# A change to a kernel

A Trainium2 kernel in raw Bass. Each change is traced through the code before it is run; then its result is given, and at the end why.

## The inputs

From the reference program:

~~~python
D_MODEL = 2048
BATCH = 1
SEQ = 256
DEPTH = 1
BLOCK = 128
N_BRANCH = 4
BRANCH_W = D_MODEL // 4
A_HEADS = 4
A_HD = BRANCH_W // (2 * A_HEADS)
B_WIDTH = BRANCH_W
B_BLOCKS = 8
B_CONV = 4
B_C = 8.0
C_HEADS = 4
C_HD = BRANCH_W // C_HEADS
D_HEADS = 8
D_KV = 2
D_GROUP = D_HEADS // D_KV
D_HD = BRANCH_W // D_HEADS
WINDOW = 128
D_FF = -(-8 * D_MODEL // (3 * 256)) * 256
IN_SIZES = (
    2 * A_HEADS * A_HD, 2 * A_HEADS * A_HD, 2 * A_HEADS * A_HD,
    B_WIDTH, B_WIDTH,
    C_HEADS * C_HD, C_HEADS * C_HD, C_HEADS * C_HD, C_HEADS,
    D_HEADS * D_HD, D_KV * D_HD, D_KV * D_HD,
    N_BRANCH * D_MODEL,
)
IN_COLS = sum(IN_SIZES)
RMS_EPS = 1e-6
NEG_INF = -1e30
HEAD_DIM = 128
N_MEM = 256
GRID_W = 64
DIL_PAIRS = ((128, 1), (512, 4), (2048, 16))
A_HEADS_PER_GROUP = 2
A_HEADS_2 = A_HEADS_PER_GROUP * len(DIL_PAIRS)
A_BLOCK = 64
B_Q_HEADS = 6
B_KV_HEADS = 2
B_QBLOCK = 128
ROPE_THETA = 10000.0
N_BRANCH_2 = 3
REL_BUCKETS = 32
REL_MAX_DIST = 1024
def setup_inputs(seed=0):
    out = dict(first_inputs(seed))
    for name, value in second_inputs(seed + 1).items():
        if name != "x":
            out[name + "_2"] = value
    return out
def setup_inputs(seed=0):
    import zlib
    import numpy as np
    out = dict(_drawn_inputs(seed))
    spreads = {}
    factors = {'b_gate': 8.0,
     'diff_lk1': 3.684,
     'diff_lq2': 3.863,
     'diff_subln': 5.655,
     'lru_ba': 8.0,
     'lru_bx': 8.0,
     'swa_sinks': 8.0,
     'norm_ffn': 3.802,
     'g_mix_2': 5.373,
     'g_qa_2': 8.0,
     'g_ka_2': 8.0,
     'g_qb_2': 8.0,
     'g_kb_2': 8.0,
     'g_mem_2': 8.0,
     'g_qc_2': 8.0,
     'g_kc_2': 8.0,
     'g_ffn_2': 8.0}
    for name, (base, spread) in spreads.items():
        noise = np.random.default_rng([zlib.crc32(name.encode()), seed]).standard_normal(out[name].shape)
        drawn = base * np.exp(spread * noise) if base else spread * noise
        out[name] = jnp.asarray(drawn.astype(out[name].dtype))
    for name, factor in factors.items():
        out[name] = (out[name] * factor).astype(out[name].dtype)
    return out
~~~

## The kernel

This version passes the check below. Parts that the changes do not touch are left out, as marked.

~~~python
import math
from contextlib import ExitStack
import numpy as np
import concourse.bass as bass
from concourse import mybir
F32 = mybir.dt.float32
F32R = mybir.dt.float32r
BF16 = mybir.dt.bfloat16
ALU = mybir.AluOpType
ACT = mybir.ActivationFunctionType
AX = mybir.AxisListType.X
P = 128
SEQ = 256
D = 2048
KT = D // P
BW = 512
NB = D // BW
D_FF = 5632
FF_PARTS = (6, 5)
CHUNK_KT = 4
HALF_KT = 2
RAW_SLOTS, PART_SLOTS = 3, 4
AHEAD = 3
EPS = 1e-6
LAM_INIT = 0.8 - 0.6 * math.exp(0.0)
MASKED = -1e30
KB = 1024
SPANS = ((0, P), (P, 3 * P))
class Block:
    def __init__(self, label, name, b, k0, kn, cols, left, fm=0, frees=1):
        self.label, self.name, self.b, self.k0, self.kn, self.cols = label, name, b, k0, kn, cols
        self.left, self.fm, self.frees = left, fm, frees
def stream_plan():
    full = lambda label, name, b, left, **kw: Block(label, name, b, 0, KT, BW, left, **kw)
    plan = [full(f"keep{b}", "w_in", b, "u", fm=0 if b == 4 else 4) for b in range(5)]
# ... lines 36 to 42 left out
    def ffn(mark, gate, up, down, left):
        blocks, block = [], 0
        for part, n in enumerate(FF_PARTS):
            for b in range(block, block + n):
                blocks += [full(f"{mark}gate{b}", gate, b, left), full(f"{mark}up{b}", up, b, left)]
            blocks += [Block(f"{mark}down{part}{j}", down, j, 4 * block, 4 * n, BW, f"{mark}hidden{part}")
                       for j in range(NB)]
            block += n
        return blocks
# ... lines 52 to 54 left out
    for n, (y, tiles) in enumerate((("y_cross", 4), ("y_gqa", 6), ("y_dil", 2))):
# ... lines 56 to 65 left out
        self.chunks, self.halves, self.last_half = [], [], []
# ... lines 67 to 79 left out
    def __getitem__(self, label):
        return self.blocks[self.at[label]]
class Lanes:
    def __init__(self):
        self.movers, self.tasks, self.made, self.took = [], [], {}, []
# ... lines 85 to 99 left out
    def active(self, name):
        return any(piece[0] == name for lane in (self.movers, self.tasks) for piece in lane)
    def finish(self, name):
        while self.active(name):
            self.step()
    def mover(self, name, part):
        self.movers.append([name, part, 0, 0])
    def task(self, name, part):
        self.tasks.append([name, part, 0, 0])
    def soon(self, name, part, at=0):
        self.tasks.insert(at, [name, part, 0, 0])
    def wrote(self, left, tiles):
        for k in tiles:
            self.made[left, k] = self.made.get((left, k), 0) + 1
    def until(self, left, k):
        while self.made.get((left, k), 0) < parts_of(left):
            assert self.movers or self.tasks, (left, k)
            self.step()
    def drain(self):
        while self.movers or self.tasks:
            self.step()
class Steps:
    def __init__(self, *names, head=()):
        self.names, self.head = names, head
    def __call__(self, name, i=0):
        if name in self.head:
            return self.head.index(name) + 1
        return len(self.head) + i * len(self.names) + self.names.index(name) + 1
LOG1P = tuple(f"log{i}" for i in range(14))
LRU_DVE = Steps("half_bias0", "half_bias1", "neg", "e", *LOG1P, "floor", "soft", "rate",
# ... lines 130 to 132 left out
LRU_ACT = Steps("e", "gate0", "gate1", "gate2", "gate3", "exp", "tanh_half", "tanh", "root", "gelu_tanh", "y_hi")
DIFF_PE = Steps("scores0", "scores1", "turn", "av", "turn_y")
DIFF_DVE = Steps("logits0", "max0", "logits1", "max1", "inv0", "inv1", "inv_lam", "p0", "p", "copy", "normed", "y_lo",
                 head=("prod0", "sum0", "prod1", "sum1", "lam_diff", "lam", "gain"))
DIFF_ACT = Steps("exp0", "exp1", "copy", "y_hi", head=("lam",))
WIN_PE = Steps("scores0", "turn0", "scores1", "turn1", "av")
WIN_DVE = Steps("logits0", "max0", "floor0", "sum0", "inv0", "copy0", "logits1", "max1", "floor1", "sum1", "inv1",
                "copy1", "y_lo", head=("neg_sink",))
WIN_ACT = Steps("exp0", "sink0", "p0", "exp1", "sink1", "p1", "y_hi")
FOX_PE = Steps("scores", "turn", "av", head=("turn_cf",))
FOX_DVE = Steps("max", "inv", "copy", "y_lo", head=("f", "neg", "e", *LOG1P, "floor", "log", "sums", "terms"))
FOX_ACT = Steps("exp", "p", "y_hi", head=("e",))
DENSE_PE = Steps("scores", "turn", "av")
DENSE_DVE = Steps("max", "inv", "y_lo")
DENSE_ACT = Steps("exp", "p", "copy", "y_hi")
DIL_PE = Steps("scores0", "scores1", "scores2", "turn0", "turn1", "av")
DIL_DVE = Steps("add0", "add1", "add2", "max", "inv", "p", "y_lo")
DIL_ACT = Steps("exp", "copy0", "copy1", "y_hi")
ROTATE = Steps("lo_a", "lo_b", "lo", "hi_a", "hi_b", "hi")
HEAD_RUNS = {"kc": [("kc", 0, 0, 4)], "qc": [("qc", 0, 0, 4)], "qb": [("qb", 0, 0, 4)],
             "kb": [("qb", 4, 0, 2), ("kb", 0, 2, 4)], "a0": [("qa", 0, 0, 4)],
             "a1": [("qa", 4, 0, 2), ("ka", 0, 2, 4)], "a2": [("ka", 2, 0, 4)]}
HEADS = tuple(HEAD_RUNS)
BLOCK_HEADS = {"mem0": "kc", "in2_0": "qc", "in2_1": "qb", "in2_2": "kb", "in2_5": "a0", "in2_6": "a1",
               "in2_7": "a2"}
def parts_of(left):
    return 1 if left in ("y_lru", "y_diff", "y_win", "y_fox", "y_cross", "y_gqa") else 2
def walk(plan, lanes, stream, evacuate, part):
    def mover(name, *args):
        lanes.mover(name, part(name.split(":")[0], *args))
    def task(name, *args):
        lanes.task(name, part(name.split(":")[0], *args))
    def soon(name, *args, at=0):
        lanes.soon(name, part(name.split(":")[0], *args), at)
# ... lines 167 to 181 left out
    def residual(blocks, kind, left=None, gain=None):
        for j, name in enumerate(blocks):
            b = plan[name]
            stream(b)
            evacuate(kind, b, j)
            if left:
                soon(f"row_squares:{name}", b, j, left)
                mover(f"resid_move:{name}", b, j, left, gain)
    def ffn(mark, left, gain):
        block = 0
        for half, n in enumerate(FF_PARTS):
# ... lines 193 to 253 left out
class Memory:
    def __init__(self, nc, ctx):
        self.nc = nc
        self.at = (nc.sbuf_base + 31) // 32 * 32
        x, raw = self.region(16 * KB), self.region(RAW_SLOTS * 8 * KB)
        hi, lo = self.region(PART_SLOTS * 4 * KB), self.region(PART_SLOTS * 4 * KB)
        u, r, q = self.region(32 * KB), self.region(48 * KB), self.region(48 * KB)
        spot = self.spot
        self.resid = spot("resid", x, 0, [2, D])
        self.raw = spot("raw", raw, 0, [RAW_SLOTS, CHUNK_KT * BW])
# ... lines 264 to 267 left out
        self.gains, self.lru_cols = self.small("gains", [6, KT]), self.small("lru_cols", [8, 4])
# ... lines 269 to 278 left out
        self.left = {}
        for name, base, kb, tiles in (("u", u, 0, KT), ("v", u, 0, KT), ("u2", u, 0, KT), ("v2", u, 0, KT),
                                      ("m", r, 0, KT), ("m2", r, 0, KT), ("f1hidden0", r, 0, 24),
                                      ("f1hidden1", r, 0, 24), ("f2hidden0", r, 0, 24), ("f2hidden1", r, 0, 24),
                                      ("mem", q, 8, KT), ("y_lru", q, 24, 4), ("y_diff", q, 32, 4),
                                      ("y_win", q, 40, 4), ("y_fox", r, 40, 4), ("y_cross", q, 36, 4),
                                      ("y_gqa", q, 24, 6), ("y_dil", q, 44, 2)):
# ... lines 286 to 302 left out
                                               spot("drive", q, 12, [4, SEQ]))
        self.work, self.work2, self.xc = (spot("lru_work", q, 16, [4, SEQ]), spot("lru_work2", q, 20, [4, SEQ]),
                                          spot("xc", q, 24, [4, SEQ]))
        self.gate = [spot(f"gate{i}", q, 4 * i, [2, BW]) for i in range(2)]
        self.mixed = spot("mixed", q, 8, [2, D])
        self.silu = [spot(f"silu{i}", q, 4 * i, [2, BW]) for i in range(2)]
        self.mem_in = [spot(f"mem_in{i}", q, 40 + 2 * i, [BW]) for i in range(2)]
        self.onehots, self.bias_rows = spot("onehots", q, 44, [BW]), spot("bias_rows", q, 46, [BW])
        self.final_row = [spot(f"final_row{i}", q, 40 + 2 * i, [BW]) for i in range(2)]
        self.dest = {"qa": spot("qaT", r, 0, [6, SEQ]), "ka": spot("kaT", r, 6, [6, SEQ]),
                     "qb": spot("qbT", r, 18, [6, SEQ]), "kb": spot("kbT", r, 24, [2, SEQ]),
                     "qc": spot("qcT", r, 28, [4, SEQ]), "kc": spot("kcT", r, 32, [4, SEQ])}
        self.va, self.vb, self.vc = (spot("va", r, 12, [2, 6 * P]), spot("vb", r, 26, [2, 2 * P]),
# ... lines 316 to 331 left out
        self.squares = {"v": col(8), "u2": col(8), "v2": col(8), "mem": col(8)}
# ... lines 333 to 335 left out
        self.gain12, self.q_gain = col(16), col(4)
# ... lines 337 to 340 left out
        self.acc = [ctx.enter_context(nc.psum_tensor(f"acc{i}", [P, 2, BW], F32)) for i in range(2)]
        self.bank = [ctx.enter_context(nc.psum_tensor(f"misc{i}", [P, BW], F32)) for i in range(4)]
    def region(self, size):
        self.at += size
        return self.at - size
    def spot(self, name, base, kb, shape, dtype=F32):
        return self.nc.alloc_sbuf_tensor_at(name, [P, *shape], dtype, offset=base + int(kb * KB))
    def small(self, name, shape, dtype=F32):
        size = int(np.prod(shape)) * (4 if dtype != BF16 else 2)
        return self.spot(name, self.region((size + 31) // 32 * 32), 0, shape, dtype)
    def columns(self, n):
        self.used_stats += n
        assert self.used_stats <= 192
        return self.stats[:, self.used_stats - n:self.used_stats]
    def stage_of(self, heads, t):
        return self.stage_m[t] if heads == "kc" else self.stage[t]
    def gain(self, which, k):
        return self.gain12[:, k:k + 1] if which == "12" else self.gains[:, which, k:k + 1]
SEMAPHORES = (
    "ident_landed", "gains_landed", "consts_landed", "filled", "act_warm",
    *(f"x_landed{t}{j}" for t in range(2) for j in range(NB)), *(f"raw_landed{i}" for i in range(RAW_SLOTS)),
    "w_hi_done", "w_lo_done", "half_read", "acc_freed0", "acc_freed1",
    "tile_turned", "tile_hi", "tile_lo", "row_total", "row_root", "pool_scaled",
    "x_squares", "diag_done", "rows_summed", "rows_copied", "cf_copied",
    "lru_dve", "lru_pe", "lru_act", "lam_landed", "diff_pe", "diff_dve", "diff_act", "diff_squares", "diff_root",
    "win_pe", "win_dve", "win_act", "fox_pe", "fox_dve", "fox_act",
    "bias_landed0", "bias_landed1", "gate_tanh", "mixed_added", "ffn_tanh", "ffn_scales", "v_squares", "u2_squares", "v2_squares",
    "mem_landed0", "mem_landed1", "mem_squares", "gain12_done", "q_gain_done",
    "spread_done", "onehots_landed", "bias_row_summed", "bias_row_copied", "bias_row_stored",
    "final_row_landed0", "final_row_landed1", "normed", "norm_squares", "rope_landed",
    "head_squares", "head_root", "head_scaled", "rotate",
    "cross_pe", "cross_dve", "cross_act", "gqa_pe", "gqa_dve", "gqa_act",
    "skew_landed0", "skew_landed1", "dil_pe", "dil_dve", "dil_act", "token0_done", "tokens_stored",
)
def tile(view, j):
    return view[:, j * P:(j + 1) * P]
def columns_of(view, j):
    return view[:, j * BW:(j + 1) * BW]
def sync_program(e, m, s, plan, dram, out):
    def load_chunk(c):
        name, b, k, n, cols = plan.chunks[c]
        if c >= RAW_SLOTS:
            e.wait_ge(s["w_lo_done"], plan.last_half[c - RAW_SLOTS] + 1)
        e.dma_start(m.raw[:, c % RAW_SLOTS, 0:n * cols], dram[name][b, :, k * cols:(k + n) * cols]).then_inc(
            s[f"raw_landed{c % RAW_SLOTS}"], 16)
    for j in range(NB):
        for t in range(2):
            e.dma_start(columns_of(m.resid[:, t, :], j), columns_of(dram["x"][t], j)).then_inc(s[f"x_landed{t}{j}"], 16)
        if j < RAW_SLOTS:
            load_chunk(j)
    for c in range(RAW_SLOTS, len(plan.chunks)):
        load_chunk(c)
    for j in range(NB):
        b = plan[f"f2down1{j}"]
        e.wait_ge(s["token0_done"], j + 1)
        e.dma_start(columns_of(out[0], j), columns_of(m.resid[:, 0, :], j)).then_inc(s["tokens_stored"], 16)
        e.wait_ge(s[f"acc_freed{b.slot}"], b.after)
        e.dma_start(columns_of(out[1], j), columns_of(m.resid[:, 1, :], j)).then_inc(s["tokens_stored"], 16)
    e.wait_ge(s["tokens_stored"], 16 * 2 * NB)
def pool_program(e, m, s, dram):
    scaled = [0]
    def inverse_root(o, squares, n, done):
        scaled[0] += 1
        e.tensor_scalar(o, squares, 1.0 / n, EPS, ALU.mult, ALU.add).then_inc(s["pool_scaled"], 1)
        e.wait_ge(s["pool_scaled"], scaled[0])
        e.tensor_tensor(o, o, m.minus_half[:, 0:o.shape[1]], ALU.pow).then_inc(s[done], 1)
    def row_root(n, o):
        e.wait_ge(s["row_total"], n + 1)
        inverse_root(o, m.totals[n], D, "row_root")
    def head_roots(i):
        for t in range(2):
            e.wait_ge(s["head_squares"], 4 * (2 * i + t + 1))
            inverse_root(m.head_ss[t], m.head_ss[t], P, "head_root")
# ... lines 414 to 419 left out
    for name, to in (("c_diag_mask", m.diag_mask[:, :]), ("c_dist_a", m.dist_a[:, :]), ("c_dist_d", m.dist_d[:, :]),
# ... lines 421 to 423 left out
                     ("lru_gate_w", m.gate_w[:, :, :])):
        e.dma_start(to, dram[name]).then_inc(s["consts_landed"], 16)
    e.dma_start(m.sink_rows[:, :], dram["sinks"].partition_broadcast(P)).then_inc(s["consts_landed"], 16)
    row_root(0, m.r_mix)
    e.wait_ge(s["lru_dve"], LRU_DVE("y_lo"))
    e.dma_start(m.lam_vec[:, :, :].rearrange("p a b -> p (a b)"), dram["lam_vectors"].partition_broadcast(P)).then_inc(
        s["lam_landed"], 16)
    for h in range(4):
        e.wait_ge(s["diff_squares"], 2 * (h + 1))
        inverse_root(m.diff_cols[:, 2:4], m.diff_cols[:, 2:4], P, "diff_root")
    row_root(1, m.row_scale["f1"][0])
    for i in range(2 * NB):
        j, t = divmod(i, 2)
        if i >= 2:
            e.wait_ge(s["mem_squares"], i - 1)
        e.dma_start(m.mem_in[i % 2][:, :], columns_of(dram["mem"][t], j)).then_inc(s[f"mem_landed{i % 2}"], 16)
    row_root(2, m.r_mem)
    def final_row(j):
        e.dma_start(m.final_row[j % 2][:, :],
                    dram["norm_final"][0:1, j * BW:(j + 1) * BW].partition_broadcast(P)).then_inc(
            s[f"final_row_landed{j % 2}"], 16)
    final_row(0)
    final_row(1)
    for h in range(6):
        if h % 2 == 0:
            if h:
                e.wait_ge(s["bias_row_summed"], h)
            e.dma_start(m.onehots[0:33, :], dram["c_onehots"][h // 2]).then_inc(s["onehots_landed"], 16)
        e.wait_ge(s["bias_row_copied"], h + 1)
        e.dma_start(dram["scratch_bias"][h], m.bias_rows[:, :]).then_inc(s["bias_row_stored"], 16)
    e.wait_ge(s["bias_row_summed"], 6)
    e.dma_start(m.rope[:, :, :, :], dram["c_rope"]).then_inc(s["rope_landed"], 16)
    e.dma_start(m.head_gain_rows[:, :, :].rearrange("p a b -> p (a b)"),
                dram["head_gain_rows"].partition_broadcast(P)).then_inc(s["rope_landed"], 16)
    row_root(3, m.r1)
    for j in (2, 3):
# ... lines 460 to 475 left out
def tensor_program(e, m, s, plan):
    lanes = Lanes()
    ready, seen = {}, {}
    bank_free = [None] * 4
    turn = {"tile": 0, "task": 0, "hi": 0, "lo": 0}
    head_ready = {}
    def need(pair):
        sem, value = pair
        if seen.get(sem, 0) < value:
            seen[sem] = value
            e.wait_ge(s[sem], value)
    def freed(b):
        return (f"acc_freed{b.slot}", b.after)
    def task_bank():
        i = 2 + turn["task"] % 2
        turn["task"] += 1
        if bank_free[i]:
            need(bank_free[i])
        return i, m.bank[i]
    def tile_bank():
        i = turn["tile"] % 2
        turn["tile"] += 1
        if bank_free[i]:
            need(bank_free[i])
        return i, m.bank[i]
    def matmul(o, w, x, start=True, stop=True):
        return e.matmul(o, w, x, start=start, stop=stop, skip_group_check=True)
    def transposes(o, tiles, done):
        for i, a in enumerate(tiles):
            t = e.transpose(o[:, i * P:(i + 1) * P], a, m.ident[:, :])
        t.then_inc(s[done], 1)
# ... lines 507 to 536 left out
    def evacuate(kind, b, *more):
        pass
    def put_tile(left, src, j, t, wait):
        i, bank = tile_bank()
        need(("ident_landed", 16))
        need(wait)
        transposes(bank, [tile(src, n) for n in range(4)], "tile_turned")
        turn["hi"] += 1
        turn["lo"] += 1
        bank_free[i] = ("tile_lo", turn["lo"])
        tiles = range(4 * j, 4 * j + 4)
        lanes.wrote(left, tiles)
        for k in tiles:
            ready[left, k] = bank_free[i]
    def x_move(j):
        for t in range(2):
            put_tile("u", columns_of(m.resid[:, t, :], j), j, t, (f"x_landed{t}{j}", 16))
        yield
    def rows():
        yield 8
        i, bank = task_bank()
        need(("diag_done", 1))
        need(("filled", 1))
        matmul(bank[:, 0:P], m.ones[:, 0:P], m.diag_r[:, 0, :], True)
        matmul(bank[:, P:2 * P], m.ones[:, 0:P], m.diag_r[:, 1, :], False).then_inc(s["rows_summed"], 1)
        bank_free[i] = ("rows_copied", 1)
# ... lines 563 to 578 left out
    def banded_scores(o, q, k, done, extra=None):
        for qt, (a, b) in enumerate(SPANS):
            mm = matmul(o[:, a:b], q[:, qt * P:(qt + 1) * P], k[:, 0:b - a], qt == 0, extra is None)
            if extra:
                mm = extra(o[:, a:b], qt)
        mm.then_inc(s[done], 1)
    def banded_av(o, v, pT, vs):
        matmul(o[:, 0:P], v[:, 0, vs], pT[:, 0:P], True, True)
        matmul(o[:, P:SEQ], v[:, 0, vs], pT[:, P:2 * P], False, False)
        return matmul(o[:, P:SEQ], v[:, 1, vs], pT[:, 2 * P:3 * P], False, True)
# ... lines 589 to 658 left out
            def extra(o, qt, h=h):
                n = P * (qt + 1)
                matmul(o, m.q_sums[0:36, h, qt * P:(qt + 1) * P], m.k_sums[0:36, h, 0:n], False, False)
                return matmul(o[:, n - P:n], m.ident[:, :], m.diag_mask[:, :], False, True)
# ... lines 663 to 677 left out
    def gate_tanh(b, q):
        yield
    def mixed_move(mark, c):
        yield
        done = ("mixed_added", (12 if mark else 0) + (4 if mark else 8) + c + 1)
        for t in range(2):
            put_tile("m" + mark, columns_of(m.mixed[:, t, :], c), c, t, done)
            yield
    def row_squares(b, j, left):
        yield
    def resid_move(b, j, left, gain):
        for t in range(2):
            put_tile(left, columns_of(m.resid[:, t, :], j), j, t, freed(b))
            yield
    def ffn_rows(mark):
        yield
    def hidden_move(b, left, j, i):
        for t in range(2):
            put_tile(left, m.silu[j % 2][:, t, :], j, t, freed(b))
            yield
    def memory():
        for i in range(2 * NB):
            j, t = divmod(i, 2)
            yield 4
            put_tile("mem", m.mem_in[i % 2], j, t, (f"mem_landed{i % 2}", 16 * (i // 2 + 1)))
            yield
    def final_rows():
        yield
    def table():
        for h in range(6):
            if h % 2 == 0:
                yield 2
            i, bank = task_bank()
            need(("spread_done", 1))
            need(("onehots_landed", 16 * (h // 2 + 1)))
            matmul(bank[:, :], m.spread[0:33, h, :], m.onehots[0:33, :]).then_inc(s["bias_row_summed"], 1)
            bank_free[i] = ("bias_row_copied", h + 1)
            yield 2
    def norm():
        yield 1 + NB + 2
# ... lines 718 to 727 left out
            transposes(bank, [tile(m.turned if rotary else m.stage_of(name, t), a) for a in range(4)], "tile_turned")
            turn["hi"] += 1
            bank_free[i] = ("tile_hi", turn["hi"])
# ... lines 731 to 808 left out
def scalar_program(e, m, s, plan, dram):
    lanes = Lanes()
    turn = {"turned": 0, "split": 0, "junk": None, "head_squares": 0}
    def activate(o, a, func, **kw):
        return e.activation(o, a, func, **kw)
    def scaled(o, a, scale):
        return e.activation(o, a, ACT.Copy, scale=scale)
    def square_sum(a, o, done, value):
        if turn["junk"]:
            e.wait_ge(s[turn["junk"][0]], turn["junk"][1])
        e.activation(m.junk[:, 0:a.shape[1]], a, ACT.Square, accum_out=o).then_inc(s[done], 1)
        turn["junk"] = (done, value)
    def split_ahead(h):
        while turn["split"] < min(h + AHEAD + 1, len(plan.halves)):
            n = turn["split"]
            c, o, cols = plan.halves[n]
            if o == 0:
                e.wait_ge(s[f"raw_landed{c % RAW_SLOTS}"], 16 * (c // RAW_SLOTS + 1))
            if n >= PART_SLOTS:
                e.wait_ge(s["half_read"], n - PART_SLOTS + 1)
            e.activation(m.w_hi[:, n % PART_SLOTS, 0:HALF_KT * cols],
                         m.raw[:, c % RAW_SLOTS, o * cols:(o + HALF_KT) * cols], ACT.Copy).then_inc(s["w_hi_done"], 1)
            turn["split"] += 1
    def bias_in(b, q):
# ... lines 833 to 844 left out
    def stream(b):
        if b.name == "w_gates":
            bias_in(b, b.b)
        for j in range(b.n):
            split_ahead(b.first + j)
            for i in range(HALF_KT):
                lanes.until(b.left, HALF_KT * j + i)
            lanes.step()
# ... lines 853 to 913 left out
    def put_tile(left, j, t, gain=None):
        bank = m.bank[turn["turned"] % 2]
        turn["turned"] += 1
        hi, o = m.left[left][0], slice(t * P, (t + 1) * P)
        e.wait_ge(s["tile_turned"], turn["turned"])
        if gain is None:
            i = activate(hi[:, 4 * j:4 * j + 4, o], bank[:, :].rearrange("p (a b) -> p a b", a=4), ACT.Copy)
        else:
            for k in range(4 * j, 4 * j + 4):
                i = scaled(hi[:, k, o], tile(bank, k - 4 * j), m.gain(gain, k))
        i.then_inc(s["tile_hi"], 1)
        lanes.wrote(left, range(4 * j, 4 * j + 4))
    def task_bank():
        turn["bank"] = turn.get("bank", -1) + 1
        return m.bank[2 + turn["bank"] % 2]
    def x_move(j):
        if j == 0:
            e.wait_ge(s["gains_landed"], 16)
        for t in range(2):
            put_tile("u", j, t, 0)
        yield
    def rows():
        yield
        for j in range(NB):
            yield
            for t in range(2):
                e.wait_ge(s[f"x_landed{t}{j}"], 16)
                square_sum(columns_of(m.resid[:, t, :], j), m.squares_x[:, NB * t + j:NB * t + j + 1],
                           "x_squares", 2 * j + t + 1)
        yield 3
        bank = task_bank()
        e.wait_ge(s["rows_summed"], 1)
        scaled(m.r_rows[:, :], bank[:, 0:SEQ], 1.0).then_inc(s["rows_copied"], 1)
    def lru():
        e.wait_ge(s["lru_dve"], LRU_DVE("e"))
# ... lines 949 to 979 left out
    def exponents(p, src, stat, done):
        for qt, (a, b) in enumerate(SPANS):
            i = activate(p[:, a:b], src[:, a:b], ACT.Exp, bias=stat[:, qt:qt + 1], accum_out=stat[:, 2 + qt:3 + qt])
        i.then_inc(s[done], 1)
    def normalise(p, stat, done):
        for qt, (a, b) in enumerate(SPANS):
            i = scaled(p[:, a:b], p[:, a:b], stat[:, 2 + qt:3 + qt])
        i.then_inc(s[done], 1)
# ... lines 988 to 1056 left out
    def gate_tanh(b, q):
        e.wait_ge(s[f"acc_freed{b.slot}"], b.after)
        activate(m.gate[q % 2][:, :, :], m.gate[q % 2][:, :, :], ACT.Tanh, scale=0.5).then_inc(s["gate_tanh"], 1)
        yield
    def mixed_move(mark, c):
        yield
        for t in range(2):
            put_tile("m" + mark, c, t)
            yield
    def row_squares(b, j, left):
        e.wait_ge(s[f"acc_freed{b.slot}"], b.after)
        for t in range(2):
            square_sum(columns_of(m.resid[:, t, :], j), m.squares[left][:, NB * t + j:NB * t + j + 1],
                       f"{left}_squares", 2 * j + t + 1)
        yield
    def resid_move(b, j, left, gain):
        if left == "u2" and j == 0:
            e.wait_ge(s["gain12_done"], 1)
        for t in range(2):
            put_tile(left, j, t, gain)
            yield
    def ffn_rows(mark):
        yield
    def hidden_move(b, left, j, i):
        for t in range(2):
            put_tile(left, j, t)
            yield
    def memory():
        for i in range(2 * NB):
            j, t = divmod(i, 2)
            yield 4
            put_tile("mem", j, t, 5)
            square_sum(m.mem_in[i % 2][:, :], m.squares["mem"][:, NB * t + j:NB * t + j + 1], "mem_squares", i + 1)
            yield
    def final_rows():
        yield
    def table():
        for h in range(6):
            if h % 2 == 0:
                yield 2
            bank = task_bank()
            e.wait_ge(s["bias_row_summed"], h + 1)
            if h:
                e.wait_ge(s["bias_row_stored"], 16 * h)
            scaled(m.bias_rows[:, :], bank[:, :], 1.0).then_inc(s["bias_row_copied"], 1)
            yield 2
    def norm():
        yield
        for j in range(NB):
            yield
            e.wait_ge(s["normed"], j + 1)
            for t in range(2):
                square_sum(columns_of(m.resid[:, t, :], j), m.squares["u2"][:, NB * t + j:NB * t + j + 1],
                           "norm_squares", 2 * j + t + 1)
        yield 2
    def heads(name, b):
        rotary = name in ("qb", "kb")
        def sums(t):
            for n in range(4):
                turn["head_squares"] += 1
                square_sum(tile(m.stage_of(name, t), n), m.head_ss[t][:, n:n + 1], "head_squares",
                           turn["head_squares"])
        def turn_heads(t):
            bank = m.bank[turn["turned"] % 2]
            turn["turned"] += 1
            e.wait_ge(s["tile_turned"], turn["turned"])
            for kind, first, a, b in HEAD_RUNS[name]:
                i = scaled(m.dest[kind][:, first:first + b - a, t * P:(t + 1) * P],
                           bank[:, a * P:b * P].rearrange("p (a b) -> p a b", a=b - a), m.gain_col[kind])
            i.then_inc(s["tile_hi"], 1)
# ... lines 1127 to 1166 left out
    def dil():
# ... lines 1168 to 1170 left out
        for n in range(4):
# ... lines 1172 to 1182 left out
            for half in range(2):
                bank = task_bank()
                e.wait_ge(s["dil_pe"], DIL_PE(f"turn{half}", n))
                scaled(turned[:, 384 * half:384 * (half + 1)], bank[:, 0:384], 1.0).then_inc(s["dil_act"], 1)
            yield
            bank = task_bank()
            yield
            e.wait_ge(s["dil_pe"], DIL_PE("av", n))
            activate(m.left["y_dil"][0][:, hh, qt * P:(qt + 1) * P], bank[:, 0:P], ACT.Copy).then_inc(s["dil_act"], 1)
            lanes.wrote("y_dil", [hh])
            yield
    e.dma_start(m.ident[:, :], dram["c_ident"]).then_inc(s["ident_landed"], 16)
    e.dma_start(m.gains[:, :, :], dram["gains"]).then_inc(s["gains_landed"], 16)
    e.wait_ge(s["filled"], 2)
    scaled(m.junk[:, 0:16], m.minus_half[:, :], 1.0).then_inc(s["act_warm"], 1)
    turn["junk"] = ("act_warm", 1)
    work = {"x_move": x_move, "rows": rows, "lru": lru, "diff": diff, "win": win, "fox": fox, "gate_tanh": gate_tanh,
            "mixed_move": mixed_move, "row_squares": row_squares, "resid_move": resid_move, "ffn_rows": ffn_rows,
            "hidden_move": hidden_move, "memory": memory, "final_rows": final_rows, "table": table, "norm": norm,
# ... lines 1202 to 1204 left out
def vector_program(e, m, s, plan):
    lanes = Lanes()
    turn = {"split": 0, "tile": 0, "lo": 0, "bank": 0, "total": 0}
    def tt(o, a, b, op):
        return e.tensor_tensor(o, a, b, op)
    def ts(o, a, s1, op0, s2=None, op1=None):
        return e.tensor_scalar(o, a, s1, None, op0) if op1 is None else e.tensor_scalar(o, a, s1, s2, op0, op1)
    def stt(o, a, c, b, op0, op1):
        return e.scalar_tensor_tensor(o, a, c, b, op0, op1)
    def split_ahead(h):
        while turn["split"] < min(h + AHEAD + 1, len(plan.halves)):
            n = turn["split"]
            c, o, cols = plan.halves[n]
            hi, lo = m.w_hi[:, n % PART_SLOTS, 0:HALF_KT * cols], m.w_lo[:, n % PART_SLOTS, 0:HALF_KT * cols]
            e.wait_ge(s["w_hi_done"], n + 1)
            tt(lo, m.raw[:, c % RAW_SLOTS, o * cols:(o + HALF_KT) * cols], hi.bitcast(F32), ALU.subtract).then_inc(
                s["w_lo_done"], 1)
            turn["split"] += 1
    def stream(b):
        for j in range(b.n):
            split_ahead(b.first + j)
            for i in range(HALF_KT):
                lanes.until(b.left, HALF_KT * j + i)
            lanes.step()
# ... lines 1229 to 1270 left out
        elif kind in ("out", "down", "out_tokens"):
# ... lines 1272 to 1297 left out
    def put_tile(left, j, t, gain=None):
        bank = m.bank[turn["tile"] % 2]
        turn["tile"] += 1
        hi, lo = m.left[left]
        o = slice(t * P, (t + 1) * P)
        e.wait_ge(s["tile_hi"], turn["tile"])
        if gain is None:
            tiles = slice(4 * j, 4 * j + 4)
            i = tt(lo[:, tiles, o], bank[:, :].rearrange("p (a b) -> p a b", a=4), hi[:, tiles, o].bitcast(F32),
                   ALU.subtract)
        else:
            for k in range(4 * j, 4 * j + 4):
                i = stt(lo[:, k, o], tile(bank, k - 4 * j), m.gain(gain, k), hi[:, k, o].bitcast(F32), ALU.mult,
                        ALU.subtract)
        turn["lo"] += 1
        i.then_inc(s["tile_lo"], 1)
        lanes.wrote(left, range(4 * j, 4 * j + 4))
    def task_bank():
        turn["bank"] += 1
        return m.bank[2 + (turn["bank"] - 1) % 2]
    def row_total(squares, done, value):
        e.wait_ge(s[done], value)
        tt_total = e.tensor_reduce(m.totals[turn["total"]], squares.rearrange("p (t j) -> p t j", j=NB), AX, ALU.add)
        tt_total.then_inc(s["row_total"], 1)
        turn["total"] += 1
    def x_move(j):
        for t in range(2):
            put_tile("u", j, t, 0)
        yield
    def rows():
        yield 6
        row_total(m.squares_x, "x_squares", 8)
        yield
        e.wait_ge(s["row_root"], 1)
        for t in range(2):
            i = ts(m.diag_r[:, t, :], m.ident[:, :], m.r_mix[:, t:t + 1], ALU.mult)
        i.then_inc(s["diag_done"], 1)
        yield
        task_bank()
    def log1p(o, a, v, v2, done, n):
        steps = [n]
        def after(i):
            i.then_inc(s[done], 1)
            steps[0] += 1
            return steps[0]
# ... lines 1343 to 1444 left out
        hi, lo = m.left["y_lru"]
# ... lines 1446 to 1448 left out
    def row_max(stat, src, done):
        for qt, (a, b) in enumerate(SPANS):
            i = e.tensor_reduce(stat[:, qt:qt + 1], src[:, a:b], AX, ALU.max, negate=True)
        i.then_inc(done, 1)
    def diff():
        done, at = s["diff_dve"], DIFF_DVE
        lam, gain = m.attn[3], m.diff_cols
# ... lines 1456 to 1543 left out
    def fox():
# ... lines 1545 to 1577 left out
        for h in range(4):
# ... lines 1579 to 1592 left out
            e.wait_ge(s["fox_act"], FOX_ACT("y_hi", h))
            tt(lo[:, h, :], bank[:, 0:SEQ], hi[:, h, :].bitcast(F32), ALU.subtract).then_inc(done, 1)
            lanes.wrote("y_fox", [h])
            yield
    def gate_tanh(b, q):
        yield
    def mixed_move(mark, c):
        yield
        for t in range(2):
            put_tile("m" + mark, c, t)
            yield
    def row_squares(b, j, left):
        yield
    def resid_move(b, j, left, gain):
        for t in range(2):
            put_tile(left, j, t, gain)
            yield
    def ffn_rows(mark):
        r, half_r, half_r2 = m.row_scale[mark]
        left, first = ("v", 0) if mark == "f1" else ("v2", 2)
        row_total(m.squares[left], f"{left}_squares", 2 * NB)
        yield
        e.wait_ge(s["row_root"], 2 if mark == "f1" else 6)
        ts(half_r, r, 0.5, ALU.mult).then_inc(s["ffn_scales"], 1)
        e.wait_ge(s["ffn_scales"], first + 1)
        tt(half_r2, r, half_r, ALU.mult).then_inc(s["ffn_scales"], 1)
    def hidden_move(b, left, j, i):
        for t in range(2):
            put_tile(left, j, t)
            yield
    def memory():
        for i in range(2 * NB):
            j, t = divmod(i, 2)
            yield 4
            put_tile("mem", j, t, 5)
            yield
        row_total(m.squares["mem"], "mem_squares", 2 * NB)
    def final_rows():
        yield
    def table():
        e.wait_ge(s["win_dve"], WIN_DVE("y_lo", 3))
        e.tensor_copy(m.spread[0:33, :, :], m.table[0:33, :].unsqueeze(2).to_broadcast([33, 6, P])).then_inc(
            s["spread_done"], 1)
        for h in range(6):
            if h % 2 == 0:
                yield 2
            task_bank()
            yield 2
# ... lines 1641 to 1663 left out
        def scale(t):
            v4 = m.stage_of(name, t)[:, :].rearrange("p (a b) -> p a b", a=4)
            e.wait_ge(s["head_root"], n + t + 1)
            if not rotary:
                i = tt(v4, v4, m.head_ss[t].unsqueeze(2).to_broadcast([P, 4, P]), ALU.mult)
            else:
                for a in range(4):
                    g = m.head_gain_rows[:, 1 if name == "kb" and a >= 2 else 0, :]
                    i = stt(v4[:, a, :], v4[:, a, :], m.head_ss[t][:, a:a + 1], g, ALU.mult, ALU.mult)
            i.then_inc(s["head_scaled"], 1)
# ... lines 1674 to 1680 left out
            e.wait_ge(s["tile_turned"], turn["tile"])
# ... lines 1682 to 1733 left out
    def dil():
# ... lines 1735 to 1738 left out
        for n in range(4):
# ... lines 1740 to 1763 left out
            e.wait_ge(s["dil_act"], DIL_ACT("y_hi", n))
            tt(lo[:, hh, o], bank[:, 0:P], hi[:, hh, o].bitcast(F32), ALU.subtract).then_inc(done, 1)
            lanes.wrote("y_dil", [hh])
            yield
    work = {"x_move": x_move, "rows": rows, "lru": lru, "diff": diff, "win": win, "fox": fox, "gate_tanh": gate_tanh,
            "mixed_move": mixed_move, "row_squares": row_squares, "resid_move": resid_move, "ffn_rows": ffn_rows,
            "hidden_move": hidden_move, "memory": memory, "final_rows": final_rows, "table": table, "norm": norm,
            "heads": heads, "dense": dense, "dil": dil}
    e.wait_ge(s["gains_landed"], 16)
    tt(m.gain12, m.gains[:, 2, :], m.gains[:, 3, :], ALU.mult).then_inc(s["gain12_done"], 1)
    walk(plan, lanes, stream, evacuate, lambda name, *args: work[name](*args))
    return lanes.took
def build(nc, dram, out):
    plan = Stream()
    with ExitStack() as ctx:
        m = Memory(nc, ctx)
        s = {name: ctx.enter_context(nc.semaphore(name)) for name in SEMAPHORES}
        took = {}
        def sync(e):
            sync_program(e, m, s, plan, dram, out)
        def pool(e):
            pool_program(e, m, s, dram)
        def tensor(e):
            took["tensor"] = tensor_program(e, m, s, plan)
        def scalar(e):
            took["scalar"] = scalar_program(e, m, s, plan, dram)
        def vector(e):
            took["vector"] = vector_program(e, m, s, plan)
        block = ctx.enter_context(nc.Block())
        block.sync(sync)
        block.gpsimd(pool)
        block.scalar(scalar)
        block.vector(vector)
        block.tensor(tensor)
        assert took["tensor"] == took["scalar"] == took["vector"]
def blocks(w, width=BW):
    k, n = w.shape
    return np.ascontiguousarray(w.reshape(k // P, P, n // width, width).transpose(2, 1, 0, 3)
                                .reshape(n // width, P, (k // P) * width))
def column(v):
    return np.ascontiguousarray(v.reshape(-1, P).T)
# ... lines 1805 to 1840 left out
def lay_out(i):
# ... lines 1842 to 1853 left out
        a[f"w_branch{k}"] = blocks(wb[pair] if n == 3 else wb)
    a["w_out"] = blocks(i["w_out"][0])
    a["w_ffn_gate"], a["w_ffn_up"] = blocks(i["w_ffn_gate"][0]), blocks(i["w_ffn_up"][0])
    a["w_ffn_down"] = blocks(i["w_ffn_down"][0])
    a["x"] = i["x"].reshape(2, P, D)
    a["mem"] = i["mem_2"].reshape(2, P, D)
    a["gains"] = np.stack([column(i[n].reshape(-1)) for n in
                           ("norm_mix", "norm_ffn", "norm_final", "g_mix_2", "g_ffn_2", "g_mem_2")], 1)
    a["norm_final"] = i["norm_final"].reshape(1, D)
    a["lru_cols"] = np.stack([column(i["lru_conv_w"][0, j]) for j in range(4)] +
                             [column(i[n][0]) for n in ("lru_conv_b", "lru_ba", "lru_bx", "lru_lambda")], 1)
    diag = np.zeros((2, 4, P, P), np.float32)
    for g, n in enumerate(("lru_wa", "lru_wx")):
# ... lines 1867 to 1892 left out
def kernel(**inputs):
    import concourse.bacc as bacc
    from concourse.bass_utils import run_bass_kernel_spmd
    arrays = lay_out({n: np.asarray(v) for n, v in inputs.items()})
    nc = bacc.Bacc("TRN2", target_bir_lowering=False, num_devices=1)
    dram = {n: nc.dram_tensor(f"in_{n}", v.shape, mybir.dt.from_np(v.dtype), kind="ExternalInput").ap()
            for n, v in arrays.items()}
    dram["scratch_bias"] = nc.dram_tensor("scratch_bias", (6, P, BW), F32, kind="Internal").ap()
    out = nc.dram_tensor("out_tokens", (2, P, D), F32, kind="ExternalOutput").ap()
    build(nc, dram, out)
    got = run_bass_kernel_spmd(nc, [{f"in_{n}": v for n, v in arrays.items()}], core_ids=[0])
    return got.results[0]["out_tokens"].reshape(1, SEQ, D)
~~~

## The check

Each version is built for the chip and then run in the instruction-level simulator with its race detector on. The run must end, and the outputs must be finite and agree with the reference within bounds. A version can fail by a data race, a semaphore race, a deadlock, NaN or inf, wrong values, a read of memory that it has not written, or a refusal by the build. The simulator fills memory that was never written with NaN and refuses most reads of bytes that still belong to an earlier tile.

## Change 1, to the kernel above

~~~diff
--- before.py
+++ after.py
@@ -156,7 +156,7 @@
 BLOCK_HEADS = {"mem0": "kc", "in2_0": "qc", "in2_1": "qb", "in2_2": "kb", "in2_5": "a0", "in2_6": "a1",
                "in2_7": "a2"}
 def parts_of(left):
-    return 1 if left in ("y_lru", "y_diff", "y_win", "y_fox", "y_cross", "y_gqa") else 2
+    return 1 if left in ("u", "mem", "y_lru", "y_diff", "y_win", "y_fox", "y_cross", "y_gqa") else 2
 def walk(plan, lanes, stream, evacuate, part):
     def mover(name, *args):
         lanes.mover(name, part(name.split(":")[0], *args))
@@ -306,7 +306,8 @@
         self.gate = [spot(f"gate{i}", q, 4 * i, [2, BW]) for i in range(2)]
         self.mixed = spot("mixed", q, 8, [2, D])
         self.silu = [spot(f"silu{i}", q, 4 * i, [2, BW]) for i in range(2)]
-        self.mem_in = [spot(f"mem_in{i}", q, 40 + 2 * i, [BW]) for i in range(2)]
+        self.xT, self.memT = spot("xT", r, 0, [KT, SEQ]), spot("memT", q, 40, [CHUNK_KT, SEQ])
+        self.mem_in = spot("mem_in", q, 44, [2, BW])
         self.onehots, self.bias_rows = spot("onehots", q, 44, [BW]), spot("bias_rows", q, 46, [BW])
         self.final_row = [spot(f"final_row{i}", q, 40 + 2 * i, [BW]) for i in range(2)]
         self.dest = {"qa": spot("qaT", r, 0, [6, SEQ]), "ka": spot("kaT", r, 6, [6, SEQ]),
@@ -357,15 +358,15 @@
     def gain(self, which, k):
         return self.gain12[:, k:k + 1] if which == "12" else self.gains[:, which, k:k + 1]
 SEMAPHORES = (
-    "ident_landed", "gains_landed", "consts_landed", "filled", "act_warm",
+    "ident_landed", "gains_landed", "first_landed", *(f"xT_landed{j}" for j in range(NB)), "consts_landed", "filled", "act_warm",
     *(f"x_landed{t}{j}" for t in range(2) for j in range(NB)), *(f"raw_landed{i}" for i in range(RAW_SLOTS)),
     "w_hi_done", "w_lo_done", "half_read", "acc_freed0", "acc_freed1",
-    "tile_turned", "tile_hi", "tile_lo", "row_total", "row_root", "pool_scaled",
+    "u_hi", "u_lo", "mem_hi", "mem_lo", "tile_turned", "tile_hi", "tile_lo", "row_total", "row_root", "pool_scaled",
     "x_squares", "diag_done", "rows_summed", "rows_copied", "cf_copied",
     "lru_dve", "lru_pe", "lru_act", "lam_landed", "diff_pe", "diff_dve", "diff_act", "diff_squares", "diff_root",
     "win_pe", "win_dve", "win_act", "fox_pe", "fox_dve", "fox_act",
     "bias_landed0", "bias_landed1", "gate_tanh", "mixed_added", "ffn_tanh", "ffn_scales", "v_squares", "u2_squares", "v2_squares",
-    "mem_landed0", "mem_landed1", "mem_squares", "gain12_done", "q_gain_done",
+    "mem_landed", "mem_squares", "gain12_done", "q_gain_done",
     "spread_done", "onehots_landed", "bias_row_summed", "bias_row_copied", "bias_row_stored",
     "final_row_landed0", "final_row_landed1", "normed", "norm_squares", "rope_landed",
     "head_squares", "head_root", "head_scaled", "rotate",
@@ -383,11 +384,17 @@
             e.wait_ge(s["w_lo_done"], plan.last_half[c - RAW_SLOTS] + 1)
         e.dma_start(m.raw[:, c % RAW_SLOTS, 0:n * cols], dram[name][b, :, k * cols:(k + n) * cols]).then_inc(
             s[f"raw_landed{c % RAW_SLOTS}"], 16)
+    half = HALF_KT * BW
+    e.dma_start(m.raw[:, 0, 0:half], dram["w_in"][0, :, 0:half]).then_inc(s["first_landed"], 16)
+    e.dma_start(m.raw[:, 0, half:2 * half], dram["w_in"][0, :, half:2 * half]).then_inc(s["raw_landed0"], 16)
+    for j in range(1, NB):
+        tiles = slice(CHUNK_KT * j, CHUNK_KT * (j + 1))
+        e.dma_start(m.xT[:, tiles, :], dram["xT"][:, tiles, :]).then_inc(s[f"xT_landed{j}"], 16)
+        if j < RAW_SLOTS:
+            load_chunk(j)
     for j in range(NB):
         for t in range(2):
             e.dma_start(columns_of(m.resid[:, t, :], j), columns_of(dram["x"][t], j)).then_inc(s[f"x_landed{t}{j}"], 16)
-        if j < RAW_SLOTS:
-            load_chunk(j)
     for c in range(RAW_SLOTS, len(plan.chunks)):
         load_chunk(c)
     for j in range(NB):
@@ -432,16 +439,19 @@
         e.wait_ge(s["diff_squares"], 2 * (h + 1))
         inverse_root(m.diff_cols[:, 2:4], m.diff_cols[:, 2:4], P, "diff_root")
     row_root(1, m.row_scale["f1"][0])
-    for i in range(2 * NB):
-        j, t = divmod(i, 2)
-        if i >= 2:
-            e.wait_ge(s["mem_squares"], i - 1)
-        e.dma_start(m.mem_in[i % 2][:, :], columns_of(dram["mem"][t], j)).then_inc(s[f"mem_landed{i % 2}"], 16)
+    for j in range(NB):
+        if j:
+            e.wait_ge(s["mem_lo"], CHUNK_KT * j)
+            e.wait_ge(s["mem_squares"], 2 * j)
+        e.dma_start(m.memT[:, :, :], dram["memT"][:, CHUNK_KT * j:CHUNK_KT * (j + 1), :]).then_inc(s["mem_landed"], 16)
+        for t in range(2):
+            e.dma_start(m.mem_in[:, t, :], columns_of(dram["mem"][t], j)).then_inc(s["mem_landed"], 16)
     row_root(2, m.r_mem)
     def final_row(j):
         e.dma_start(m.final_row[j % 2][:, :],
                     dram["norm_final"][0:1, j * BW:(j + 1) * BW].partition_broadcast(P)).then_inc(
             s[f"final_row_landed{j % 2}"], 16)
+    e.wait_ge(s["mem_lo"], KT)
     final_row(0)
     final_row(1)
     for h in range(6):
@@ -549,8 +559,9 @@
         for k in tiles:
             ready[left, k] = bank_free[i]
     def x_move(j):
-        for t in range(2):
-            put_tile("u", columns_of(m.resid[:, t, :], j), j, t, (f"x_landed{t}{j}", 16))
+        for k in range(CHUNK_KT * j, CHUNK_KT * (j + 1)):
+            ready["u", k] = ("u_lo", k + 1)
+            lanes.wrote("u", [k])
         yield
     def rows():
         yield 8
@@ -696,11 +707,14 @@
             put_tile(left, m.silu[j % 2][:, t, :], j, t, freed(b))
             yield
     def memory():
-        for i in range(2 * NB):
-            j, t = divmod(i, 2)
+        for j in range(NB):
             yield 4
-            put_tile("mem", m.mem_in[i % 2], j, t, (f"mem_landed{i % 2}", 16 * (i // 2 + 1)))
-            yield
+            for k in range(CHUNK_KT * j, CHUNK_KT * (j + 1)):
+                ready["mem", k] = ("mem_lo", k + 1)
+                lanes.wrote("mem", [k])
+                if k % HALF_KT:
+                    yield
+            yield 2
     def final_rows():
         yield
     def table():
@@ -819,10 +833,12 @@
         e.activation(m.junk[:, 0:a.shape[1]], a, ACT.Square, accum_out=o).then_inc(s[done], 1)
         turn["junk"] = (done, value)
     def split_ahead(h):
-        while turn["split"] < min(h + AHEAD + 1, len(plan.halves)):
+        while turn["split"] < min(h + min(AHEAD, h + 1) + 1, len(plan.halves)):
             n = turn["split"]
             c, o, cols = plan.halves[n]
-            if o == 0:
+            if n == 0:
+                e.wait_ge(s["first_landed"], 16)
+            elif o == 0 or n == 1:
                 e.wait_ge(s[f"raw_landed{c % RAW_SLOTS}"], 16 * (c // RAW_SLOTS + 1))
             if n >= PART_SLOTS:
                 e.wait_ge(s["half_read"], n - PART_SLOTS + 1)
@@ -929,8 +945,10 @@
     def x_move(j):
         if j == 0:
             e.wait_ge(s["gains_landed"], 16)
-        for t in range(2):
-            put_tile("u", j, t, 0)
+        e.wait_ge(s[f"xT_landed{j}"], 16)
+        for k in range(CHUNK_KT * j, CHUNK_KT * (j + 1)):
+            scaled(m.left["u"][0][:, k, :], m.xT[:, k, :], m.gain(0, k)).then_inc(s["u_hi"], 1)
+            lanes.wrote("u", [k])
         yield
     def rows():
         yield
@@ -1082,12 +1100,18 @@
             put_tile(left, j, t)
             yield
     def memory():
-        for i in range(2 * NB):
-            j, t = divmod(i, 2)
+        for j in range(NB):
             yield 4
-            put_tile("mem", j, t, 5)
-            square_sum(m.mem_in[i % 2][:, :], m.squares["mem"][:, NB * t + j:NB * t + j + 1], "mem_squares", i + 1)
-            yield
+            e.wait_ge(s["mem_landed"], 48 * (j + 1))
+            for k in range(CHUNK_KT * j, CHUNK_KT * (j + 1)):
+                scaled(m.left["mem"][0][:, k, :], m.memT[:, k - CHUNK_KT * j, :], m.gain(5, k)).then_inc(s["mem_hi"], 1)
+                lanes.wrote("mem", [k])
+                if k % HALF_KT:
+                    yield
+            for t in range(2):
+                square_sum(m.mem_in[:, t, :], m.squares["mem"][:, NB * t + j:NB * t + j + 1], "mem_squares",
+                           2 * j + t + 1)
+                yield
     def final_rows():
         yield
     def table():
@@ -1191,8 +1215,9 @@
             activate(m.left["y_dil"][0][:, hh, qt * P:(qt + 1) * P], bank[:, 0:P], ACT.Copy).then_inc(s["dil_act"], 1)
             lanes.wrote("y_dil", [hh])
             yield
+    e.dma_start(m.gains[:, :, :], dram["gains"]).then_inc(s["gains_landed"], 16)
+    e.dma_start(m.xT[:, 0:CHUNK_KT, :], dram["xT"][:, 0:CHUNK_KT, :]).then_inc(s["xT_landed0"], 16)
     e.dma_start(m.ident[:, :], dram["c_ident"]).then_inc(s["ident_landed"], 16)
-    e.dma_start(m.gains[:, :, :], dram["gains"]).then_inc(s["gains_landed"], 16)
     e.wait_ge(s["filled"], 2)
     scaled(m.junk[:, 0:16], m.minus_half[:, :], 1.0).then_inc(s["act_warm"], 1)
     turn["junk"] = ("act_warm", 1)
@@ -1212,7 +1237,7 @@
     def stt(o, a, c, b, op0, op1):
         return e.scalar_tensor_tensor(o, a, c, b, op0, op1)
     def split_ahead(h):
-        while turn["split"] < min(h + AHEAD + 1, len(plan.halves)):
+        while turn["split"] < min(h + min(AHEAD, h + 1) + 1, len(plan.halves)):
             n = turn["split"]
             c, o, cols = plan.halves[n]
             hi, lo = m.w_hi[:, n % PART_SLOTS, 0:HALF_KT * cols], m.w_lo[:, n % PART_SLOTS, 0:HALF_KT * cols]
@@ -1320,15 +1345,22 @@
         tt_total = e.tensor_reduce(m.totals[turn["total"]], squares.rearrange("p (t j) -> p t j", j=NB), AX, ALU.add)
         tt_total.then_inc(s["row_total"], 1)
         turn["total"] += 1
+    def take_low(left, source, gain, k, hi_done, lo_done):
+        hi, lo = m.left[left]
+        e.wait_ge(s[hi_done], k + 1)
+        stt(lo[:, k, :], source, m.gain(gain, k), hi[:, k, :].bitcast(F32), ALU.mult, ALU.subtract).then_inc(
+            s[lo_done], 1)
+        lanes.wrote(left, [k])
     def x_move(j):
-        for t in range(2):
-            put_tile("u", j, t, 0)
+        for k in range(CHUNK_KT * j, CHUNK_KT * (j + 1)):
+            take_low("u", m.xT[:, k, :], 0, k, "u_hi", "u_lo")
         yield
     def rows():
         yield 6
         row_total(m.squares_x, "x_squares", 8)
         yield
         e.wait_ge(s["row_root"], 1)
+        e.wait_ge(s["ident_landed"], 16)
         for t in range(2):
             i = ts(m.diag_r[:, t, :], m.ident[:, :], m.r_mix[:, t:t + 1], ALU.mult)
         i.then_inc(s["diag_done"], 1)
@@ -1604,6 +1636,8 @@
     def row_squares(b, j, left):
         yield
     def resid_move(b, j, left, gain):
+        if left == "u2" and j == 0:
+            tt(m.gain12, m.gains[:, 2, :], m.gains[:, 3, :], ALU.mult).then_inc(s["gain12_done"], 1)
         for t in range(2):
             put_tile(left, j, t, gain)
             yield
@@ -1621,11 +1655,13 @@
             put_tile(left, j, t)
             yield
     def memory():
-        for i in range(2 * NB):
-            j, t = divmod(i, 2)
+        for j in range(NB):
             yield 4
-            put_tile("mem", j, t, 5)
-            yield
+            for k in range(CHUNK_KT * j, CHUNK_KT * (j + 1)):
+                take_low("mem", m.memT[:, k - CHUNK_KT * j, :], 5, k, "mem_hi", "mem_lo")
+                if k % HALF_KT:
+                    yield
+            yield 2
         row_total(m.squares["mem"], "mem_squares", 2 * NB)
     def final_rows():
         yield
@@ -1769,8 +1805,6 @@
             "mixed_move": mixed_move, "row_squares": row_squares, "resid_move": resid_move, "ffn_rows": ffn_rows,
             "hidden_move": hidden_move, "memory": memory, "final_rows": final_rows, "table": table, "norm": norm,
             "heads": heads, "dense": dense, "dil": dil}
-    e.wait_ge(s["gains_landed"], 16)
-    tt(m.gain12, m.gains[:, 2, :], m.gains[:, 3, :], ALU.mult).then_inc(s["gain12_done"], 1)
     walk(plan, lanes, stream, evacuate, lambda name, *args: work[name](*args))
     return lanes.took
 def build(nc, dram, out):
@@ -1857,6 +1891,8 @@
     a["w_ffn_down"] = blocks(i["w_ffn_down"][0])
     a["x"] = i["x"].reshape(2, P, D)
     a["mem"] = i["mem_2"].reshape(2, P, D)
+    for to, of in (("xT", i["x"]), ("memT", i["mem_2"])):
+        a[to] = of.reshape(SEQ, KT, P).transpose(2, 1, 0)
     a["gains"] = np.stack([column(i[n].reshape(-1)) for n in
                            ("norm_mix", "norm_ffn", "norm_final", "g_mix_2", "g_ffn_2", "g_mem_2")], 1)
     a["norm_final"] = i["norm_final"].reshape(1, D)
~~~

### Trace

1. Hunks in order.
- `parts_of`: "u" and "mem" count one write per tile.
- Memory: `xT` at r 0..16 KB, `memT` at q 40..44, `mem_in` becomes one `[2, BW]` spot at q 44..48.
- Semaphores: `first_landed`, `xT_landed0..3`, `u_hi/u_lo`, `mem_hi/mem_lo`, one `mem_landed`.
- Sync: chunk 0 as two DMAs, xT quarters 1..3, then x.
- Pool: memT and mem loads per j, and a wait on `mem_lo` before `final_row`.
- Tensor: `x_move` and `memory` lose their transposes.
- Scalar and Vector: direct hi and lo from xT/memT; `split_ahead` ramps; DMA order on Scalar; `rows` on Vector waits for ident; `gain12` is computed in `resid_move`.
- `lay_out`: adds `xT` and `memT`.

2. Does the host layout match? `reshape(SEQ, KT, P).transpose(2, 1, 0)` gives [128, 16, 256], with element (p, k, t) = x[t, 128k+p]. `column` is `reshape(-1, P).T`, so gain k at p is feature 128k+p. The old transpose put the same value at hi[p, k, t]. The values agree.

3. Chunk 0. `half = 2*512 = 1024`; bytes 0..4 KB of slot 0 signal `first_landed`, the next 4 KB `raw_landed0`. Half 0 waits `first_landed` 16; half 1 takes the `n == 1` arm and waits `raw_landed0` 16*(0+1) = 16. Half 2 is chunk 1 with o == 0 and waits `raw_landed1` 16. Chunks 1 and 2 load at j = 1, 2; chunk 0 is not loaded twice. Chunk 3 reuses slot 0 after `w_lo_done` 2, and Vector's second subtraction follows Scalar's wait at 16, so the first 16 is complete before the next increments start. The wait for 32 is unambiguous.

4. Ramp. h=0: limit 0+1+1 = 2. h=1: 1+2+1 = 4. h=2: 2+3+1 = 6, and from there AHEAD is 3. At h=2, halves 4 and 5 wait `half_read` 1 and 2. Those need only halves 0 and 1 with u tiles 0..3, written in the first mover. Scalar and Vector use the same formula. At h=0 the Tensor half 0 has its part. No cycle appears.

5. u. Scalar j=0 waits `gains_landed` and `xT_landed0`, writes hi k=0..3, `u_hi` to 4. Vector waits `u_hi` k+1 and writes lo, `u_lo` k+1. Tensor sets `ready["u", k] = ("u_lo", k + 1)`. Middle: j=2, k=8..11, values 9..12; last k=15, value 16. All increments come from one in-order engine. Vector lost its own `gains_landed` wait; `u_hi` is posted after Scalar's, so the order is transitive. The line consuming `ready` is left out, but it is the same dictionary of pairs as for the tile path.

6. Are xT bytes overwritten early? The kept blocks go to destinations partly left out. Any evacuation of keep0 needs all 16 u tiles multiplied, hence `u_lo` 16, hence both readers of xT finished. The Pool constants land at addresses that are left out (`gate_w`, masks, and others), so an overlap with r 0..16 cannot be excluded or shown from the printed lines. `m` at r 0 comes much later.

7. Bank turns. The x path removed 8 tile turns on each of Tensor (`turn["tile"]`, hi, lo), Scalar (`turned`) and Vector (`tile`, `lo`); memory removed 8 more on each. Counts stay equal, and the next put_tile starts with bank 0 on all three. Task banks are untouched.

8. ident. Tensor formerly met `ident_landed` in the first put_tile. Now the first transposes or fox's `m.ident` might come before any put_tile. Vector's rows has `e.wait_ge(s["ident_landed"], 16)` before `diag_done`, and Tensor's rows has `need(("diag_done", 1))`. That orders ident for everything Tensor issues after rows. The task order in walk is left out; the attention inputs rely on row scales from rows, which puts it first.

9. resid. The residual add on Vector once followed x through tile_hi. Scalar's rows still waits each `x_landed{t}{j}` and posts `x_squares`; Vector waits for 8 before `row_total`. The later in-place write is ordered. Sync issues x before any waiting chunk, so Scalar cannot starve.

10. gain12. Vector writes it at the start of `resid_move` u2 j=0 and reads it as a pointer scalar in the following stt. The Trainium skill's page on VectorE says a same-engine read after write can be stale without a semaphore. Here `put_tile` waits `tile_hi`; Scalar posts that value only after `e.wait_ge(s["gain12_done"], 1)`. The wait thus covers the write's completion, and no cycle arises since Vector increments first. Vector's read of gains follows `u_hi`.

11. mem loads. j=0 issues three DMAs: 48. Scalar waits 48, full sum of all three. j=1 waits `mem_lo` 4 and `mem_squares` 2, so memT readers (hi before lo) and mem_in readers are done; then 96. j=3 waits 12 and 6, then 192. No next DMA is in flight during a wait, so mixed increments cannot satisfy it.

12. Addresses. memT is 4*256*4 = 4 KB at q 40; mem_in 2*512*4 = 4 KB at q 44..48. mem hi/lo is 32 KB at q 8..40: no overlap; silu is q 0..8. y_win (q 40..48), y_diff, y_lru and mixed are older users. The first load follows `row_root(1)`, which needs all `v_squares`, each after `acc_freed` of the out blocks, so branch and mixed reads are over. Hi writes lost their Tensor dependency but retain this one. final_row at q 40 waits `mem_lo` 16. onehots at q 44 follow `row_root(2)`, which needs `mem_squares` 8; bias_rows at q 46 follow onehots through `bias_row_summed`.

13. Lanes. Per j: Tensor 4+1+1+2 = 8; Scalar 4+1+1+1+1 = 8; Vector 4+1+1+2 = 8. Writes of k fall in the same trip on each, so `until` and the assert on `took` see equal sequences. Total 32 trips against 40 before. One question remains: Vector's `row_total` now comes three trips after tile 15 instead of one. If mem0's evacuation waited for r_mem without those trips, it would hang. The task has `yield 4` gaps to run beside the FFN and finishes 8 trips earlier than before; whether walk calls `finish` is left out. The shorter total makes a new hang unlikely.

14. Operands. Scalar reads F32 SBUF with a [P,1] scale; Vector stt reads SBUF tiles from partition 0, same quadrant; DMAs touch SBUF and DRAM only. No region grows, and the semaphores number about a hundred.

15. Weighing. Every printed path is ordered. The riskiest new access is the xT read at r 0..16 KB, closed against evacuations by `ready["u", k] = ("u_lo", k + 1)` but not against unseen constant addresses; next is the late `row_total`. Neither shows a fault, so a pass is forecast.

Verdict before the run: it passes the check (chance of passing: 82 in 100).

### Result

The version passed the check. It also gave the right result on a Trainium2 chip.

## Why change 1 passed

A near version failed with a data race:

~~~text
RaceCondition: Single-core race (core 0)
READ(ident_53) without proper synchronization with prior op WRITE(ident_53) that updates ident_landed to 16, but this READ only waited on ident_landed >= 0. The prior op is SDMA packets on HWDGE queue of Activation (qActDynamicHW) engines 0,1,2,3,4,5,6,7,8,9,10,11,12,13,14,15 (#2 on engine 0).
Prior Instruction I-1424 : ACT DMACopy out=[dt.float32@ident_53_set:[[128, 128], [1, 128]]] in=[dt.float32@in_c_ident_set:[[128, 128], [1, 128]]] queue=qActDynamicHW mode=Copy oob_is_err=True cce_op=AluOpType.bypass single_packet=False ant_dge_precooked=True  update:S[ident_landed]+=16
[cut]
~~~

From that version to this one:

~~~diff
--- before.py
+++ after.py
@@ -1361,4 +1361,5 @@
         yield
         e.wait_ge(s["row_root"], 1)
+        e.wait_ge(s["ident_landed"], 16)
         for t in range(2):
             i = ts(m.diag_r[:, t, :], m.ident[:, :], m.r_mix[:, t:t + 1], ALU.mult)
~~~

The easiest place to break was the identity matrix. Before the change, Tensor's `put_tile` met `need(("ident_landed", 16))` and only then raised `tile_turned`. Scalar waited for that and raised `tile_hi`, and Vector's `put_tile` waited for `tile_hi`. Vector's `rows` thereby inherited the order for its read of `m.ident`.

The new `u` path has no transpose. Vector follows `u_hi`, which rests on `gains_landed` and the `xT_landed{j}` semaphores. Neither those nor `row_root` shows that the ident DMA has landed. The line that keeps the version right is `e.wait_ge(s["ident_landed"], 16)`, just before `ts(m.diag_r[:, t, :], m.ident[:, :], ...)`.

The near version lacks only that line. Its message reports a READ of `ident_53` that "only waited on ident_landed >= 0" after the ACT DMACopy. The printed part does not name the reader; it is likely this `ts`, since the added line stands before it.

The deciding rule comes from the message and from the skill's DMA page: the full increment, reached by a wait, shows that the data has landed, and a lower count does not. Issue on a queue does not. Tensor takes the order on through `need(("diag_done", 1))`.

The removed `gains_landed` wait is replaced by Scalar's wait ahead of `u_hi`.

The trace in hindsight. The forecast was right. Step 8 decided it: it named the lost `ident_landed` path and the wait in `rows` that replaces it, though it examined Tensor's reads more than Vector's own. The recounts agree: the split limits are 2, 4 and 6; the lane totals are 32 against 40; `mem_landed` reaches 48 and at last 192.

Steps 5, 6, 8 and 13 rested partly on left-out lines: the line that consumes `ready`, the addresses of the constants, the task order in `walk`, and where `finish` is called. The pass settles those doubts for the simulator's check: no race over `xT` and no hang from the later `row_total`. The chip run gave the right result, which does not prove every schedule there.

To carry over. When a change removes transposes that carried a wait on a constant's load, list every other reader of that constant, on every engine, and find the wait on its full DMA count that now precedes each.
